# Re-tuned projection queue and tie-break seed in the list-scheduled hybrid attention kernel, with the deferred-issue hooks removed

A Trainium2 kernel in Tile, reviewed for correctness before it was run.

## The reference

~~~python
import jax, jax.numpy as jnp
from jax import lax
import numpy as np
D_MODEL = 1024
BATCH = 1
SEQ = 512
DEPTH = 1
CHUNK = 64
Q_BLOCK = 128
EPS = 1e-6
MLA_HEADS = 8
MLA_NOPE = 64
MLA_ROPE = 32
MLA_V = 64
MLA_Q_RANK = 384
MLA_KV_RANK = 256
ROPE_BASE = 10000.0
MLA_WIDTH = MLA_HEADS * MLA_V
DSA_HEADS = 8
DSA_HEAD_DIM = 64
DSA_WIDTH = DSA_HEADS * DSA_HEAD_DIM
IDX_HEADS = 8
IDX_DIM = 32
TOPK_MAX = 256
REL_BUCKETS = 32
REL_MAX_DIST = 128
IN_SPLITS = (MLA_Q_RANK, MLA_KV_RANK, MLA_ROPE, MLA_WIDTH,
             DSA_WIDTH, DSA_WIDTH, DSA_WIDTH, DSA_WIDTH,
             IDX_HEADS * IDX_DIM, IDX_DIM, IDX_HEADS,
             D_MODEL, D_MODEL)
IN_TOTAL = sum(IN_SPLITS)
kernel_name = 'hybrid_mla_dsa_gated_parallel'
def rmsnorm(x, g):
    xf = x.astype(jnp.float32)
    y = xf * lax.rsqrt(jnp.mean(xf * xf, axis=-1, keepdims=True) + EPS)
    return (y * g.astype(jnp.float32)).astype(x.dtype)
def rope(x, pos):
    half = x.shape[-1] // 2
    freqs = ROPE_BASE ** (-jnp.arange(half, dtype=jnp.float32) / half)
    ang = pos.astype(jnp.float32)[:, None] * freqs[None, :]
    cos = jnp.cos(ang)[None, :, None, :].astype(x.dtype)
    sin = jnp.sin(ang)[None, :, None, :].astype(x.dtype)
    x1, x2 = x[..., :half], x[..., half:]
    return jnp.concatenate([x1 * cos - x2 * sin, x1 * sin + x2 * cos], axis=-1)
def t5_bucket(rel):
    nb = REL_BUCKETS // 2
    max_exact = nb // 2
    ret = (rel > 0).astype(jnp.int32) * nb
    n = jnp.abs(rel)
    nf = jnp.maximum(n, 1).astype(jnp.float32)
    large = max_exact + (jnp.log(nf / max_exact) / np.log(REL_MAX_DIST / max_exact)
                         * (nb - max_exact)).astype(jnp.int32)
    large = jnp.minimum(large, nb - 1)
    return ret + jnp.where(n < max_exact, n, large)
def to_blocks(a):
    return jnp.moveaxis(a.reshape((a.shape[0], -1, Q_BLOCK) + a.shape[2:]), 1, 0)
def from_blocks(a):
    a = jnp.moveaxis(a, 0, 1)
    return a.reshape((a.shape[0], -1) + a.shape[3:])
def mla_attention(q_nope, q_pe, k_nope, k_pe, v, pos):
    scale = (MLA_NOPE + MLA_ROPE) ** -0.5
    key_chunk = pos // CHUNK
    def block(args):
        qn, qp, qpos = args
        logits = (jnp.einsum('bqhd,bkhd->bhqk', qn, k_nope)
                  + jnp.einsum('bqhr,bkr->bhqk', qp, k_pe))
        logits = logits.astype(jnp.float32) * scale
        mask = key_chunk[None, :] <= (qpos // CHUNK)[:, None]
        logits = jnp.where(mask[None, None], logits, -jnp.inf)
        p = jax.nn.softmax(logits, axis=-1).astype(v.dtype)
        return jnp.einsum('bhqk,bkhd->bqhd', p, v)
    out = lax.map(block, (to_blocks(q_nope), to_blocks(q_pe), pos.reshape(-1, Q_BLOCK)))
    return from_blocks(out)
def dsa_attention(q, k, v, q_idx, k_idx, w_idx, rel_bias, pos, topk):
    scale = DSA_HEAD_DIM ** -0.5
    key_chunk = pos // CHUNK
    gather = jax.vmap(lambda src, ids: src[ids])
    def block(args):
        qb, qi, wi, qpos = args
        qchunk = qpos // CHUNK
        s = jnp.einsum('bqhd,bkd->bqhk', qi, k_idx).astype(jnp.float32) * (IDX_DIM ** -0.5)
        score = jnp.einsum('bqhk,bqh->bqk', jax.nn.relu(s),
                           wi.astype(jnp.float32) * (IDX_HEADS ** -0.5))
        admissible = key_chunk[None, :] <= qchunk[:, None]
        score = jnp.where(admissible[None], score, -jnp.inf)
        _, idx = lax.top_k(score, topk)
        valid = (idx // CHUNK) <= qchunk[None, :, None]
        k_sel = gather(k, idx)
        v_sel = gather(v, idx)
        logits = jnp.einsum('bqhd,bqkhd->bhqk', qb, k_sel).astype(jnp.float32) * scale
        bias = rel_bias[t5_bucket(idx - qpos[None, :, None])]
        logits = logits + jnp.transpose(bias, (0, 3, 1, 2)).astype(jnp.float32)
        logits = jnp.where(valid[:, None], logits, -jnp.inf)
        p = jax.nn.softmax(logits, axis=-1).astype(v.dtype)
        return jnp.einsum('bhqk,bqkhd->bqhd', p, v_sel)
    out = lax.map(block, (to_blocks(q), to_blocks(q_idx), to_blocks(w_idx),
                          pos.reshape(-1, Q_BLOCK)))
    return from_blocks(out)
def setup_inputs(seed: int = 0) -> dict:
    key = jax.random.key(seed)
    ks = jax.random.split(key, 13)
    def dense(k, shape):
        return jax.random.normal(k, shape, jnp.float32) * shape[-2] ** -0.5
    def gain(k, shape):
        return 1.0 + 0.05 * jax.random.normal(k, shape, jnp.float32)
    return {
        'x': jax.random.normal(ks[0], (BATCH, SEQ, D_MODEL), jnp.float32),
        'norm_g': gain(ks[1], (DEPTH, D_MODEL)),
        'w_in': dense(ks[2], (DEPTH, D_MODEL, IN_TOTAL)),
        'g_q_lat': gain(ks[3], (DEPTH, MLA_Q_RANK)),
        'w_uq': dense(ks[4], (DEPTH, MLA_Q_RANK, MLA_HEADS * (MLA_NOPE + MLA_ROPE))),
        'g_kv_lat': gain(ks[5], (DEPTH, MLA_KV_RANK)),
        'w_ukv': dense(ks[6], (DEPTH, MLA_KV_RANK, MLA_HEADS * (MLA_NOPE + MLA_V))),
        'w_o_a': dense(ks[7], (DEPTH, MLA_WIDTH, D_MODEL)),
        'w_o_b': dense(ks[8], (DEPTH, DSA_WIDTH, D_MODEL)),
        'w_out': dense(ks[9], (DEPTH, D_MODEL, D_MODEL)),
        'rel_bias': 0.5 * jax.random.normal(ks[10], (REL_BUCKETS, DSA_HEADS), jnp.float32),
        'final_g': gain(ks[11], (D_MODEL,)),
    }
def reference(x, norm_g, w_in, g_q_lat, w_uq, g_kv_lat, w_ukv, w_o_a, w_o_b, w_out,
              rel_bias, final_g):
    B, S, _ = x.shape
    pos = jnp.arange(S, dtype=jnp.int32)
    topk = min(TOPK_MAX, S // 4)
    cuts = np.cumsum(IN_SPLITS)[:-1].tolist()
    for l in range(DEPTH):
        h = rmsnorm(x, norm_g[l])
        (q_lat, c_kv, k_rope, z_a, q_b, k_b, v_b, z_b,
         q_idx, k_idx, w_idx, gate_a, gate_b) = jnp.split(h @ w_in[l], cuts, axis=-1)
        q = (rmsnorm(q_lat, g_q_lat[l]) @ w_uq[l]).reshape(B, S, MLA_HEADS, MLA_NOPE + MLA_ROPE)
        q_nope, q_pe = q[..., :MLA_NOPE], rope(q[..., MLA_NOPE:], pos)
        kv = (rmsnorm(c_kv, g_kv_lat[l]) @ w_ukv[l]).reshape(B, S, MLA_HEADS, MLA_NOPE + MLA_V)
        k_nope, v_a = kv[..., :MLA_NOPE], kv[..., MLA_NOPE:]
        k_pe = rope(k_rope[:, :, None, :], pos)[:, :, 0, :]
        y_a = mla_attention(q_nope, q_pe, k_nope, k_pe, v_a, pos).reshape(B, S, MLA_WIDTH)
        y_a = y_a * jax.nn.silu(z_a)
        y_b = dsa_attention(q_b.reshape(B, S, DSA_HEADS, DSA_HEAD_DIM),
                            k_b.reshape(B, S, DSA_HEADS, DSA_HEAD_DIM),
                            v_b.reshape(B, S, DSA_HEADS, DSA_HEAD_DIM),
                            q_idx.reshape(B, S, IDX_HEADS, IDX_DIM), k_idx, w_idx,
                            rel_bias, pos, topk).reshape(B, S, DSA_WIDTH)
        y_b = y_b * jax.nn.silu(z_b)
        merged = (jax.nn.sigmoid(gate_a) * (y_a @ w_o_a[l])
                  + jax.nn.sigmoid(gate_b) * (y_b @ w_o_b[l]))
        x = x + merged @ w_out[l]
    return rmsnorm(x, final_g)
_drawn_inputs = setup_inputs
def setup_inputs(seed=0):
    import zlib
    import numpy as np
    out = dict(_drawn_inputs(seed))
    spreads = {}
    factors = {'norm_g': 4.559, 'g_q_lat': 8.0, 'g_kv_lat': 8.0, 'rel_bias': 3.131}
    for name, (base, spread) in spreads.items():
        noise = np.random.default_rng([zlib.crc32(name.encode()), seed]).standard_normal(out[name].shape)
        drawn = base * np.exp(spread * noise) if base else spread * noise
        out[name] = __import__('jax').numpy.asarray(drawn.astype(out[name].dtype))
    for name, factor in factors.items():
        out[name] = (out[name] * factor).astype(out[name].dtype)
    return out
~~~

## The kernel before

This version passed the check below.

Parts that the change does not touch are left out, as marked.

~~~python
import math
import random
from contextlib import ExitStack
import numpy as np
import concourse.bass as bass
import concourse.tile as tile
from concourse import mybir
from concourse._compat import with_exitstack
F32 = mybir.dt.float32
F32R = mybir.dt.float32r
BF16 = mybir.dt.bfloat16
AF = mybir.ActivationFunctionType
ALU = mybir.AluOpType
AX = mybir.AxisListType
ET = mybir.EngineType
P = 128
S = 512
D = 1024
NK = D // P
NT = S // P
QR, KVR, RD, NOPE, VD, HD = 384, 256, 32, 64, 64, 64
NH = 8
MW = NH * VD
CHUNK = 64
TOPK = 128
EPS = 1e-6
OFF_Q, OFF_KV, OFF_KR, OFF_ZA, OFF_QB, OFF_KB, OFF_VB, OFF_ZB = 0, 384, 640, 672, 1184, 1696, 2208, 2720
OFF_QI, OFF_KI, OFF_WI, OFF_GA, OFF_GB = 3232, 3488, 3520, 3528, 4552
NREL = 640
MASK = -1e30
FILL = -3.0e38
MARK = -3.4e38
NSLOT = 73
NRAW = 4
# ... lines 35 to 43 left out
class View:
# ... lines 45 to 54 left out
    def n(self):
# ... lines 56 to 58 left out
        return n
class Step:
    abias = 0.0
    late = 0.0
    moves = 0.0
    pair = False
    pbias = None
    def __init__(self, options, outs, ins):
        self.options, self.outs, self.ins = options, outs, ins
    def then(self, more):
        (eng, t, emit), = self.options
        self.options = [(eng, t, lambda: (emit(), more()))]
        return self
class Get:
# ... lines 73 to 77 left out
class Pool_:
    def __init__(self, bufs, fresh=None):
        self.free = list(bufs)
        self.used = {}
        self.fresh = fresh
    def give(self, req):
# ... lines 84 to 86 left out
        self.used[req.cls] = self.used.get(req.cls, 0) + 1
        b = self.free.pop(0)
        b.cls = req.cls
        b.home = self
        if self.fresh:
            b.tile, b.written = self.fresh(b, req.cls), False
        return b
def put(*bufs):
    for b in bufs:
        b.home.used[b.cls] -= 1
        b.home.free.append(b)
# ... lines 98 to 100 left out
class Flow:
    @staticmethod
    def lat(src, dst):
        if src == dst or src == "SP" or src is None:
            return 0.0
        if dst == "PE":
            return 0.26
        return {"PE": 0.2, "ACT": 0.15, "DVE": 0.16, "POOL": 0.08}[src]
    def __init__(self):
        self.free = {"PE": 0.6, "ACT": 0.6, "DVE": 0.6, "POOL": 0.6, "SP": 0.6}
        self.hw, self.dma, self.adma = 0.6, 0.0, 0.0
        self.pbias = -1.0
        self.port = 0.0
        self.threads = []
        self.draw = random.Random(DRAW)
    def spawn(self, gen, prio):
        t = Thread(gen, prio, self.draw.random() * NUDGE)
# ... lines 118 to 120 left out
    def advance(self, t, value):
        try:
            t.req = t.gen.send(value)
        except StopIteration:
            t.alive = False
            self.threads.remove(t)
    def settled(self, step, eng, start):
        s = start
# ... lines 129 to 133 left out
    def start(self, step, eng):
# ... lines 135 to 139 left out
        for b in step.outs:
            if not eng == b.by == "SP":
                s = max(s, b.w + self.lat(b.by, eng))
            for e, r in b.reads.items():
# ... lines 144 to 148 left out
    def run(self, stop=None):
        while self.threads:
# ... lines 151 to 165 left out
            for t in self.threads:
                if isinstance(t.req, Step):
                    for i, (eng, dur, emit) in enumerate(t.req.options):
                        s = self.start(t.req, eng)
                        key = ((self.settled(t.req, eng, s) if eng in SETTLE and s < math.inf else s) + BIAS * t.prio + t.nudge, t.prio)
                        if len(t.req.options) > 1:
                            fin = s + dur + {"POOL": self.pbias if t.req.pbias is None else t.req.pbias, "ACT": t.req.abias}.get(eng, 0.0)
                            cand = (fin, s, eng, dur, emit, key)
                        else:
                            cand = (0.0, s, eng, dur, emit, key)
                        if i == 0 or cand[0] < mine[0]:
                            mine = cand
                    if best is None or mine[5] < best[1][5]:
                        best = (t, mine)
            if best is None or best[1][1] == math.inf:
                raise RuntimeError("stuck: " + "; ".join(f"{t.gen.__name__}@{t.gen.gi_frame.f_lineno} {type(t.req).__name__} {getattr(t.req, 'cls', '')}" for t in self.threads))
            t, (_, s, eng, dur, emit, _) = best
            emit()
            step = t.req
            if eng == "SP":
                self.free["SP"] = s + 0.05
                self.hw = max(self.hw, s) + (0.65 if step.ins and step.outs else 0.475)
                self.dma = max(self.dma, self.hw + 0.65)
                self.dma += dur * (SLOW if self.dma < 7.3 else 1.0)
                end = self.dma + (2.2 if step.ins and step.outs else 1.0) + step.late
            else:
                self.free[eng] = end = s + dur
                if self.shares(step, eng):
                    self.port = end
                if step.moves and eng == "ACT":
                    self.adma = max(self.adma, end + (1.1 if end < 7.3 else 1.5)) + step.moves * (SLOW if end < 7.3 else 1.0)
                    end = self.adma + 1.0
                elif step.moves:
                    self.dma = max(self.dma, end + 1.0) + step.moves
                    end = self.dma + 1.0
            for b in step.ins:
                b.r = b.reads[eng] = max(b.r, end)
            for b in step.outs:
                b.w = max(b.w, end)
                b.written, b.by = True, eng
            self.advance(t, None)
RAW_LAG = {"DVE": 0.125, "POOL": 0.1, "ACT": 0.1}
BIAS = 0.01
NUDGE = 0.01
DRAW = 64
PSQUARE = -50
SETTLE = {'PE': {'DVE': 2.0, 'ACT': 2.0, 'POOL': 2.0, 'SP': 1.0}, 'SP': {'DVE': 1.0, 'ACT': 1.0, 'POOL': 1.0}}
TC_ARGS = {}
@with_exitstack
def tile_block(ctx: ExitStack, tc: tile.TileContext, a: dict, out: bass.AP, bias_dram: bass.AP):
    nc = tc.nc
    const = ctx.enter_context(tc.tile_pool(name="const", bufs=1))
    psum = ctx.enter_context(tc.tile_pool(name="psum", bufs=1, space=bass.MemoryType.PSUM))
    flow = Flow()
    run, spawn = flow.run, flow.spawn
    ctx.enter_context(tc.manual_schedule(engines={ET.PE, ET.DVE, ET.Activation, ET.Pool, ET.SP}))
    def fixed(name, shape, dt=F32):
        return Buf(const.tile(shape, dt, name=name), name)
    slots = ctx.enter_context(tc.tile_pool(name="slots", bufs=1, reuse_waits="tile"))
    rounded = {"w", "wo", "xg", "h", "qs", "th", "lat", "op", "qpe", "ph", "vv", "ys", "mg", "oh", "hs"}
    uid = [0]
    def fresh(b, cls):
        uid[0] += 1
        return slots.tile([P, S], F32R if cls in rounded else F32, tag=b.name, name=f"{b.name}_{cls}{uid[0]}", bufs=1)
    SB = Pool_([Buf(None, f"s{i}") for i in range(NSLOT)], fresh)
    RAW = Pool_([fixed(f"raw{i}", [P, 1024]) for i in range(NRAW)])
    VV = Pool_([fixed(f"vv{i}", [P, 4, NT, P], F32R) for i in range(2)])
    QHI = Pool_([fixed(f"qhi{i}", [P, S], F32R) for i in range(4)])
    SMALL = Pool_([fixed(f"sm{i}", [P, 8]) for i in range(16)])
    PS = Pool_([Buf(psum.tile([P, 512], F32, name=f"ps{i}"), f"ps{i}") for i in range(8)])
# ... lines 236 to 242 left out
    def sc(x):
        return x.ap if isinstance(x, View) else x
    def bufs(*vs):
        return [v.buf for v in vs if isinstance(v, View)]
    def act_opt(dst, src, func=AF.Copy, scale=None, bias=None, accum=None):
        t = (0.05 if in_ps(src) else 0.1) + 0.00083 * src.n + ((0.18 if in_ps(src) else 0.09) if accum is not None else 0) + (0.09 if isinstance(scale, View) else 0)
        def emit():
            if func == AF.Copy and scale is None:
                nc.scalar.copy(dst.ap, src.ap)
            else:
# ... lines 253 to 259 left out
                nc.scalar.activation(dst.ap, src.ap, func, **kw)
        return ("ACT", t, emit)
    def act(dst, src, func=AF.Copy, scale=None, bias=None, accum=None):
        step = Step([act_opt(dst, src, func, scale, bias, accum)], bufs(dst, accum), bufs(src, scale, bias))
        step.count = 2 if accum is not None else 1
        return step
# ... lines 266 to 268 left out
    def tt(dst, x, y, op, engs=("DVE",)):
        opts = []
        for e in engs:
            if e == "DVE":
                opts.append(("DVE", 0.07 + 0.00104 * x.n, lambda: nc.vector.tensor_tensor(dst.ap, x.ap, y.ap, op=op)))
            else:
                opts.append(("POOL", 0.15 + 0.0021 * x.n, lambda: nc.gpsimd.tensor_tensor(dst.ap, x.ap, y.ap, op=op)))
        step = Step(opts, bufs(dst), bufs(x, y))
        step.pair = not (in_ps(x) or in_ps(y))
        return step
    BOTH = ("DVE", "POOL")
    def stt(dst, x, s, y, op0, op1):
        step = Step([("DVE", (0.13 if isinstance(s, View) else 0.07) + 0.00104 * x.n,
                      lambda: nc.vector.scalar_tensor_tensor(dst.ap, x.ap, sc(s), y.ap, op0=op0, op1=op1))],
                    bufs(dst), bufs(x, s, y))
        step.pair = not (in_ps(x) or in_ps(y))
        return step
    def ts(dst, x, s1, s2, op0, op1=None):
        t = 0.1 + (0.00104 if in_ps(x) else 0.00052) * x.n
        kw = {} if op1 is None else {"op1": op1}
        step = Step([("DVE", t, lambda: nc.vector.tensor_scalar(dst.ap, x.ap, sc(s1), s2, op0, **kw))],
                    bufs(dst), bufs(x, s1))
        step.pair = not in_ps(x) and x.n > 8
        return step
    def scale_by(dst, x, s, engs=BOTH):
        opts = []
        for e in engs:
# ... lines 296 to 301 left out
            else:
                opts.append(act_opt(dst, x, AF.Copy, s))
        step = Step(opts, bufs(dst), bufs(x, s))
        step.pair = not in_ps(x)
        return step
    def small_pow(dst, src, mul):
        yield Step([("POOL", 0.17, lambda: nc.gpsimd.tensor_scalar(dst.ap, src.ap, mul, EPS, ALU.mult, ALU.add))],
                   bufs(dst), bufs(src))
        yield power(dst)
    def power(dst):
        w = dst.n
        return Step([("POOL", 0.3 + 0.17 * w,
                      lambda: nc.gpsimd.tensor_tensor(dst.ap, dst.ap, neghalf.tile[:, :w], op=ALU.pow))],
                    bufs(dst), bufs(dst))
    def lo_part(lo, x, hi, engs=BOTH):
        return tt(lo, x, hi.f, ALU.subtract, ("DVE",) if in_ps(x) else engs)
    def split_scaled(hi, lo, x, c):
        yield act(hi, x, AF.Copy, scale=c)
        yield stt(lo, x, c, hi.f, ALU.mult, ALU.subtract)
    def pe(time, outs, ins, emit, count=1):
        step = Step([("PE", time, emit)], bufs(*outs), bufs(*ins))
        step.count = count
        return step
    def mm(ps, pairs, start, stop, more=False):
        def emit():
            for i, (l, r) in enumerate(pairs):
                nc.tensor.matmul(ps.ap, l.ap, r.ap, start=start and i == 0, stop=stop and i == len(pairs) - 1, skip_group_check=more)
        t = len(pairs) * (0.0133 + pairs[0][1].n / 2400)
        return pe(t, [ps], [v for p in pairs for v in p], emit, len(pairs))
    def spans(columns):
        t, before = 0.0, S
        for n in columns:
            t += 0.11 if n <= P and before <= P else 0.0133 + n / 2400
            before = n
        return t
    def mm3(ps, w, x, start, stop, more=False):
        return mm(ps, [(w[0], x[0]), (w[0], x[1]), (w[1], x[0])], start, stop, more)
    def cut(pair, sl):
        return pair[0][:, sl], pair[1][:, sl]
    def turn(parts):
        def emit():
            for d, s in parts:
                nc.tensor.transpose(d.ap, s.ap, ident.tile)
        return pe(0.109 * len(parts), [d for d, _ in parts], [s for _, s in parts] + [ident.all], emit, len(parts))
    held = []
    def hold(n, emit):
        return lambda: held.append([n, emit])
    def passed():
        for x in list(held):
            x[0] -= 1
            if not x[0]:
                held.remove(x)
                x[1]()
    def dma(dst, src):
        d, s = (v.ap if isinstance(v, View) else v for v in (dst, src))
        n = 4
        for x in (dst.ap if isinstance(dst, View) else src.ap).shape:
            n *= x
        return Step([("SP", n / 360000.0, lambda: (nc.sync.dma_start(d, s), passed()))], bufs(dst), bufs(src))
    def pool_dma(dst, src):
        s = src.ap if isinstance(src, View) else src
        step = Step([("POOL", 1.03, lambda: nc.gpsimd.dma_start(dst.ap, s))], bufs(dst), bufs(src))
        step.moves = 4.0 * dst.n * dst.ap.shape[0] / 360000
        yield step
    def act_dma(dst, src):
        step = Step([("ACT", 0.41, lambda: nc.scalar.dma_start(dst.ap, src))], bufs(dst), [])
        step.moves = 4.0 * dst.n * dst.ap.shape[0] / 360000
        return step
    def act_move(dst, src):
        d = dst.ap if isinstance(dst, View) else dst
        step = Step([("ACT", 0.3, lambda: nc.scalar.dma_start(d, src.ap))], bufs(dst), bufs(src))
        step.moves = 4.0 * src.n * src.ap.shape[0] / 360000
        return step
    def backward(v):
        a = v.ap
        (row, col) = a.ap
        return View(v.buf, bass.AP(a.tensor, a.offset + (col[1] - 1) * col[0], [row, [-col[0], col[1]]]))
    def pool_dma_out(dst, src):
        step = Step([("POOL", 1.03, lambda: nc.gpsimd.dma_start(dst, src.ap))], [], bufs(src))
        step.moves = 4.0 * src.n * src.ap.shape[0] / 360000
        yield step
    def memset(eng, v, value):
        n = {"DVE": 0.01, "POOL": 0.03}[eng] + 0.0005 * v.n
        e = nc.vector if eng == "DVE" else nc.gpsimd
        return Step([(eng, n, lambda: e.memset(v.ap, value))], bufs(v), [])
    ident = fixed("ident", [P, P])
    normg = fixed("normg", [P, NK])
# ... lines 389 to 402 left out
    TOK = [slice(t * P, (t + 1) * P) for t in range(NT)]
    LO, HI = slice(0, 256), slice(256, 512)
    SCORED = slice(P, S)
    PIECES = (slice(256, S), slice(P, 256), slice(0, P))
    SWAP = [(k + 16) % 32 for k in range(32)]
# ... lines 408 to 421 left out
    def warm_up():
# ... lines 423 to 426 left out
        for i in range(NWARM):
            step = pe(WARM, [ps.all], [zeros.all], fill(256))
            if i == NWARM - 1:
                step.then(fill(256)).then(fill(256))
            yield step
        put(ps)
    def setup_pool():
# ... lines 434 to 443 left out
        yield act(kpe[0].all[64:68, :], raw.all[64:68, :])
        for q in list(QHI.free):
            yield from pool_dma(q.all.f[96:100, :], rounded_.all.f[0:4, :])
        put(raw, rounded_)
# ... lines 448 to 489 left out
    def square_sum(xn, dst):
        x = xn.all.f
        step = act(x, x, AF.Square, accum=dst.all)
        step.options.append(("DVE", 0.19 + 0.00104 * x.n, lambda: nc.vector.tensor_tensor_reduce(
            x.ap, x.ap, x.ap, op0=ALU.mult, op1=ALU.add, scale=1.0, scalar=0.0, accum_out=dst.tile)))
        step.pair = True
# ... lines 496 to 628 left out
    def normed(k):
# ... lines 630 to 635 left out
        yield act(hi.all, tmp.all.f)
        yield lo_part(lo.all, tmp.all.f, hi.all)
        put(tmp)
        hT[k] = (hi, lo)
    def rope(dst, src, rows):
        sw = yield slot("tmp", TCAP)
        yield Until(lambda: "rope" in done)
        yield Step([("DVE", 0.6, lambda: nc.vector.stream_shuffle(sw.all.f[rows].ap, src.ap, SWAP))],
                   [sw], bufs(src))
        yield tt(dst, src, ropec[rows], ALU.mult)
        yield tt(sw.all.f[rows], sw.all.f[rows], ropes[rows], ALU.mult, BOTH)
# ... lines 647 to 680 left out
    def take_qi(banks):
        for m in range(2):
# ... lines 683 to 688 left out
            yield act(th[:, SCORED], tmp.all.f[:, SCORED])
            yield lo_part(tl[:, SCORED], tmp.all.f[:, SCORED], th[:, SCORED])
            put(tmp)
            for j in range(4):
                q = yield slot("qs")
                for c, t in enumerate((th, tl, th)):
                    if c < QPOOL:
                        yield from pool_dma(q.all.f[32 * c : 32 * c + 32, SCORED], t.all.f[32 * j : 32 * j + 32, SCORED])
# ... lines 697 to 700 left out
    def take_kx(raw, users):
# ... lines 702 to 710 left out
        yield act(k[32:64, :], kx[0:32, :])
        yield lo_part(k[64:96, :], kx[0:32, :], k[0:32, :])
        ks.append(k)
        kr = yield slot("tmp", TCAP)
# ... lines 715 to 717 left out
        yield act(kpe[0][r, :], kr.all.f[r, :])
        yield lo_part(kpe[1][r, :], kr.all.f[r, :], kpe[0][r, :])
        put(kr)
        done.add("kpe")
    score_users = [NT - 1]
    def scores(i):
        n = P * (i + 1)
        work = mask[i]
        for h in range(NH):
            yield Until(lambda: h in qs and ks)
            ps = yield bank("lg")
            yield pe(0.005 + n / 2400, [ps.all], [qs[h].all, ks[0].all], lambda: nc.tensor.matmul(
                ps.tile[:, :n], qs[h].tile[:96, TOK[i]], ks[0].tile[:96, :n], start=True, stop=True))
            yield act(ps[:, :n], ps[:, :n], AF.Relu, scale=RD ** -0.5)
# ... lines 732 to 742 left out
    def topk(i):
        n = P * (i + 1)
        work = mask[i]
        for r in range(TOPK // 8):
            m8 = yield Get(SMALL)
            t = 0.07 + 0.00104 * n
            yield Step([("DVE", t, lambda: nc.vector.max(m8.tile, work.tile))], [m8], [work])
            yield Step([("DVE", t, lambda: nc.vector.match_replace(work.tile, m8.tile, work.tile, MARK))], [work], [m8])
            put(m8)
        yield ts(work.all, work.all, MARK, MASK, ALU.not_equal, ALU.mult)
# ... lines 753 to 755 left out
    def bias_table():
# ... lines 757 to 763 left out
            yield from pool_dma(raw.all[:64, :320], a["onehot"][:, 320 * c : 320 * c + 320])
            oh.append((yield slot("oh")))
            yield act(oh[c].all[:64, :320], raw.all[:64, :320])
            put(raw)
        toep = yield slot("tmp", TCAP)
        toep2 = yield slot("tmp", TCAP)
        for tp, o, c0, c1 in ((toep, oh[0], 0, 320), (toep2, oh[1], 320, 640)):
            ps = yield bank("pv")
            yield pe(0.14, [ps.all], [rbs.all, o.all], lambda: nc.tensor.matmul(
                ps.tile[:NH, :320], rbs.tile, o.tile[:64, :320], start=True, stop=True))
            yield act(tp.all.f[:NH, : c1 - c0], backward(ps[:NH, : c1 - c0]))
            put(ps)
            yield from pool_dma_out(bass.AP(bias_dram.tensor, NREL - c1, [[NREL, NH], [1, c1 - c0]]), tp.all.f[:NH, : c1 - c0])
        put(*oh, toep, toep2)
        done.add("bias")
    jobs = []
    sums_due = [SUMS_AT]
    class Job:
        def __init__(self, src, widths, body, cls="w", cap=None, prep=None):
            self.src, self.widths, self.body, self.raw, self.parts, self.cls, self.cap = src, widths, body, None, {}, cls, cap or WCAP
            self.prep = prep
            jobs.append(self)
    def fetcher():
        yield is_done("loads")
        for n, job in enumerate(jobs):
            raw = yield Get(RAW)
            dst = raw[:, : sum(job.widths)]
            if len(job.src.shape) == 3:
                dst = dst.re("p (b c) -> p b c", b=job.src.shape[1])
            step = dma(dst, job.src)
            if n in PASSED:
                step.options = [("SP", step.options[0][1], hold(PASSED[n], step.options[0][2]))]
            yield step
            job.raw = raw
    def splitter():
        for job in jobs:
            yield Until(lambda: job.raw is not None)
            if job.prep:
                if job.body:
                    yield from job.prep(job)
                else:
                    spawn(job.prep(job), 9)
                continue
            for p, w in enumerate(job.widths):
                o = sum(job.widths[:p])
                yield from split_w(job.raw[:, o : o + w], w, job.parts, p, job.cls, job.cap, p == len(job.widths) - 1)
    def multiplier():
        for job in jobs:
            if job.body:
                yield from job.body(job)
    def whole(pair):
        return pair[0].all, pair[1].all
    def proj(name, c, take, prio):
        def body(job):
            yield Until(lambda: 0 in job.parts and 0 in hT)
            ps = yield bank("mm")
# ... lines 820 to 830 left out
    def input_sums():
        yield Until(lambda: sums_due[0] in done)
        for k in range(4):
# ... lines 834 to 843 left out
            for i in range(2):
                hi = yield slot("hs")
                lo = yield slot("hs")
                yield act(hi.all, f[i].all.f)
                yield soon(lo_part(lo.all, f[i].all.f, hi.all))
                put(f[i])
                hs[k, i] = (hi, lo)
# ... lines 851 to 854 left out
    def proj2(first, second):
        parts, raws = {}, []
        def hold(job):
            raws.append(job.raw)
            yield Until(lambda: True)
        def split_t(n, x):
            hi = yield slot("w", PCAP)
            lo = yield slot("w", PCAP)
            yield act(hi.all, x)
            yield soon(lo_part(lo.all, x, hi.all))
            parts[n] = (hi, lo)
        def prep(job):
# ... lines 867 to 883 left out
            put(raws[0])
            yield from split_t(3, b22)
            put(raws[1])
        def times(n, ps, more=False):
            for k in range(4):
                yield Until(lambda: n in parts and (k, 0) in hs and (k, 1) in hs)
                yield mm3(ps[:, :256], cut(parts[n], slice(k * P, k * P + P)), side(n, k), k == 0 and not more, k == 3, more)
            put(*parts[n])
        def body(job):
            out = []
            for _ in range(2):
                out.append((yield slot("pair")))
            views = [o.all.f[:, c] for o in out for c in (LO, HI)]
            yield from seven(times, lambda ps: ps[:, :256], views[0], views[1], views[2], views[3], lambda: spawn(give(out), 3))
            pair_done()
        def give(out):
            for o, (name, c, take, prio) in zip(out, (first, second)):
                spawn(take(o), prio)
            return
            yield
        left[0] += 1
        pairs_left[0] += 1
        Job(a[first[0]][first[1]], [512, 512], None, prep=hold)
        Job(a[second[0]][second[1]], [512, 512], body, prep=prep)
    passed_by = []
    def seven(times, part, c11, c21, c12, c22, end):
        sums = set()
        def take(key, step, release=None):
            yield step
            if release:
                put(release)
            sums.add(key)
            if len(sums) == 7:
                end()
        def add(dst, ps, y):
            step = tt(dst, part(ps), y, ALU.add)
            return step.then(lambda: [passed_by.pop()() for _ in list(passed_by)])
        x = yield bank("mm")
        yield from times(1, x)
        spawn(take("1", act(c22, part(x))), 0)
        y = yield bank("mm")
        yield from times(6, y)
        yield Until(lambda: "1" in sums)
        spawn(take("u2", add(c12, y, c22)), 0)
        yield from times(2, x, True)
        spawn(take("c11", act(c11, part(x)), x), 0)
        yield Until(lambda: "u2" in sums)
        yield from times(7, y, True)
        spawn(take("u3", add(c21, y, c22), y), 0)
        z = yield bank("mm")
        yield from times(5, z)
        yield Until(lambda: "u3" in sums)
        spawn(take("c22", add(c22, z, c21)), 0)
        v = yield bank("mm")
        yield from times(4, v)
        yield Until(lambda: "c22" in sums)
        spawn(take("c21", add(c21, v, c21), v), 0)
        yield from times(3, z, True)
        spawn(take("c12", add(c12, z, c12), z), 0)
    def pair_done():
        hT_done()
# ... lines 945 to 949 left out
    def values2():
        parts, raws = {}, []
        def hold(job):
            raws.append(job.raw)
            yield Until(lambda: True)
        def split_t(n, x, release=None):
            r = []
            for i in range(2):
                hi = yield slot("w", PCAP)
                lo = yield slot("w", PCAP)
                yield act(hi.all, x[i])
                yield soon(lo_part(lo.all, x[i], hi.all))
                r.append((hi, lo))
            if release:
# ... lines 964 to 991 left out
                yield Until(lambda: n in parts and (k, 0) in hs and (k, 1) in hs)
                pair = parts[n][k // 2]
                w = cut(pair, slice(256 * (k % 2), 256 * (k % 2) + 256))
                x = side(n, k)
                for i in range(2):
                    yield mm3(ps[:, 256 * i : 256 * i + 256], cut(x, slice(i * P, i * P + P)), w, k == 0 and i == 0 and not more, k == 3 and i == 1, more)
                if k % 2:
                    put(*pair)
        def body(job):
            out = []
            for _ in range(4):
                out.append((yield slot("pair")))
            def end():
                for half in range(2):
                    spawn(take(half, out[2 * half : 2 * half + 2]), 8)
            yield from seven(times, lambda ps: ps.all, *(o.all.f for o in out), end)
            pair_done()
        def take(half, out):
            v = yield Get(VV)
            for u in range(2):
                dst = View(v, v.tile[:, :, 2 * u : 2 * u + 2, :].rearrange("p h t d -> p t h d"))
                src = out[u].all.f.re("p (t h d) -> p t h d", t=2, d=64)
                hi, lo = dst[:, :, :, 0:64], dst[:, :, :, 64:128]
                yield act(hi, src)
                step = lo_part(lo, src, hi)
                if half == 1 and u == 0:
                    step.options = [(e, t, lambda emit=emit: passed_by.append(emit)) for e, t, emit in step.options]
                yield step
                put(out[u])
            vv_users["b", half] = 4
            vv["b", half] = v
        left[0] += 1
        pairs_left[0] += 1
        for c in range(4):
            Job(a["w_vb"][c], [512, 512], body if c == 3 else None, prep=prep if c == 3 else hold)
    pairs_left = [0]
    waiting = []
    def in_pairs(item):
        waiting.append(item)
        if len(waiting) == 2:
            proj2(*waiting)
            waiting.clear()
    left = [0]
    def hT_done():
        left[0] -= 1
        if left[0] == 0:
            for pair in hT.values():
                put(*pair)
            done.add("projections")
    sig = {}
    def gate(name, c, how=proj):
        def take(ps):
# ... lines 1044 to 1077 left out
    def values(br, half):
# ... lines 1079 to 1081 left out
        def take(u):
# ... lines 1083 to 1090 left out
            yield act(hi, src)
            yield lo_part(lo, src, hi)
            put(ps)
            ready.append(u)
# ... lines 1095 to 1098 left out
        def body(chunk):
            def run(job):
# ... lines 1101 to 1105 left out
                for k in range(per * chunk, per * chunk + per):
                    part, o = divmod(k - per * chunk, 2)
                    yield Until(lambda: part in job.parts and (br == "b" or 3 + k in lat))
                    x = lat[3 + k] if br == "a" else hT[k]
                    w = cut(job.parts[part], slice(256 * o, 256 * o + 256))
                    for t in range(NT):
                        c = slice(256 * (t % 2), 256 * (t % 2) + 256)
                        yield mm3(banks[t // 2][:, c], cut(x, TOK[t]), w, k == 0 and t % 2 == 0, k == nk - 1 and t % 2 == 1)
                    if o == 1:
                        put(*job.parts[part])
                if chunk == chunks - 1:
                    for u in range(2):
# ... lines 1118 to 1130 left out
    SC_A = (NOPE + RD) ** -0.5
# ... lines 1132 to 1159 left out
    def mla_job(j):
        lat_users[0] += 1
        def take(ps, kind):
# ... lines 1163 to 1167 left out
            first, second = [hi, lo], []
            for part, t in enumerate((hi, lo)):
                if kind or part:
                    s = yield slot("op")
                else:
                    s = yield Get(QHI)
                yield dma(s.all.f[0:64, :], t.all.f[64:128, :])
                second.append(s)
                if not kind and not part:
                    s = yield Get(QHI)
                    yield dma(s.all.f[0:64, :], t.all.f[0:64, :])
                    first[0] = s
                    put(hi)
            yield is_done("rope", "kpe") if kind else Until(lambda: (2 * j + 1) // 4 in qpe)
            for b, pair in enumerate((first, second)):
                h = 2 * j + b
                pr = slice(32 * (h % 4), 32 * (h % 4) + 32)
# ... lines 1185 to 1206 left out
    LOCK = Pool_([Buf(None, "lock")])
    ya, yb = {}, {}
    def attend(br, h, probs, ready, prio):
# ... lines 1210 to 1237 left out
        for kts in ((0,), (1, 3), (2,)):
            seq = []
            for c in range(2):
                for kt in kts:
                    pt, src, dst = parts[kt]
                    seq.append((ps[:, dst], v4[:, kt, :], turned[pt][c][:, src]))
            def emit():
                for n, (o, v, p) in enumerate(seq):
                    nc.tensor.matmul(o.ap, v.ap, p.ap, start=kts[0] == 0 and n == 0, stop=kts[0] == 2 and n == 1, skip_group_check=len(kts) > 1)
# ... lines 1247 to 1302 left out
    def logits(ps, rows, parts):
        seq = []
        for n, (q, k) in enumerate(parts):
            for i in rows:
                seq.append((logits_of(ps, rows, i), q(i), k(P * (i + 1)), n == 0 and i == rows[0], n == len(parts) - 1))
        def emit():
            for o, q, k, start, stop in seq:
                nc.tensor.matmul(o.ap, q.ap, k.ap, start=start, stop=stop, skip_group_check=len(rows) > 1)
# ... lines 1311 to 1575 left out
    def scale_out(t):
# ... lines 1577 to 1590 left out
        def half_out(half, engs):
# ... lines 1592 to 1594 left out
            if t == 1 and half:
                yield Step([("ACT", 0.06, lambda: nc.scalar.dma_start(dst, x.ap))], [], bufs(x))
            else:
                yield dma(dst, x)
# ... lines 1599 to 1609 left out
    def output():
# ... lines 1611 to 1614 left out
        def keep_half(ps, dst, i, release):
            s = yield slot("part")
            yield act(s.all.f, ps.all, AF.Copy, scale=0.5)
            if release:
# ... lines 1619 to 1690 left out
    outs = [(p, c) for p, n in ((1, 2), (7, 4), (2, 2), (6, 2), (5, 4), (4, 2), (3, 2)) for c in range(n)]
    for item in QUEUE.split():
        kind, n = item[:2].lower(), item[2:]
        how = proj if item[0].islower() else lambda *tile: in_pairs(tile)
        if kind == "ga" or kind == "gb":
            gate("w_" + kind, int(n), how)
        elif kind == "za" or kind == "zb":
            silu2("w_" + kind, int(n), how)
        elif kind == "pe":
            qpe_job()
        elif kind == "ma":
            mla_job(int(n))
        elif item == "VB":
            values2()
        elif kind in ("va", "vb"):
            values(kind[1], int(n))
        elif kind == "sb":
            dsa_jobs(int(n), how)
        elif kind == "ou":
            out_job(*outs.pop(0))
    for m in range(2 * NK):
        branch_out("ab"[m // NK], m % NK)
        for _ in range(OUT_AT.count(m)):
            out_job(*outs.pop(0))
    for o in outs:
        out_job(*o)
# ... lines 1717 to 1739 left out
    spawn(input_sums(), PSUMS)
    spawn(fetch_gates(), 9)
    spawn(final_loads(), 20)
    spawn(output(), 15)
    run()
PSQ = 0.0
PSET = 0.0
NORM = ('DVE', 'POOL', 'ACT')
NORM_B = ('DVE', 'ACT')
NORM_BIAS = -0.5
GROUPS = ((0, 1, 2, 3),)
NWARM = 14
WARM = 0.22
XAT = 3
QPOOL = 1
PHCAP = 8
WCAP = 8
TCAP = 5
PTOPK = 15.0
PSCORE = 13.0
PFILL = 14.0
PHEAD = 4.0
OUT_AT = (0, 2, 4, 8, 10, 11, 13)
ORDER = ((2, 0), (1,), (3,))
QUEUE = 'ga0 ga1 pe ma0 va0 ga2 za0 ma1 va1 ga3 za1 ma2 ga4 za2 ma3 ga5 za3 sb0 zb0 ga6 ga7 sb1 VB GB0 GB1 sb2 zb1 GB2 GB3 sb3 zb2 GB4 GB5 ou zb3 gb6 ou gb7 ou'
LATE = 0.5
SLOW = 1.36
PSUMS = 8.0
PCAP = 10
PASSED = {7: 2, 8: 2, 9: 2, 10: 6}
SUMS_AT = ("a", 5)
AWAY = (0, 1, 2, 3, 4, 5, 6, 7)
def _shape_constants():
    half = RD // 2
    freqs = (np.float32(10000.0) ** (-np.arange(half, dtype=np.float32) / np.float32(half))).astype(np.float32)
    ang = np.arange(S, dtype=np.float32)[:, None] * freqs[None, :]
    cos, sin = np.cos(ang).T.astype(np.float32), np.sin(ang).T.astype(np.float32)
    ropec = np.tile(np.concatenate([cos, cos], 0), (4, 1))
    ropes = np.tile(np.concatenate([-sin, sin], 0), (4, 1))
    rel = np.arange(-511, NREL - 511)
    n = np.abs(rel)
    nf = np.maximum(n, 1).astype(np.float32)
    large = 8 + (np.log(nf / np.float32(8)) / np.float32(np.log(16)) * np.float32(8)).astype(np.int32)
    bucket = (rel > 0) * 16 + np.where(n < 8, n, np.minimum(large, 15))
    onehot = (np.arange(32)[:, None] == bucket[None, :]).astype(np.float32)
    tile_of, half = np.arange(S) // P, np.arange(S) % P // CHUNK
    rows = np.arange(NT)[:, None] == tile_of[None, :]
    chunk = np.stack([rows * (half == 0), rows * (half == 1) * np.float32(MASK)]).astype(np.float32)
    return {"ident": np.eye(P, dtype=np.float32), "ropec": ropec, "ropes": ropes,
            "onehot": np.concatenate([onehot, onehot]), "chunk": chunk}
def _pack(w, kper):
    k, c = w.shape
    return np.ascontiguousarray(w.reshape(k // (P * kper), kper, P, c).transpose(0, 2, 1, 3).reshape(-1, P, kper * c))
def _tiles(w):
# ... lines 1794 to 1826 left out
def kernel(**inputs):
# ... lines 1828 to 1831 left out
    aps = {k: nc.dram_tensor(k, v.shape, F32, kind="ExternalInput").ap() for k, v in arrays.items()}
    out = nc.dram_tensor("out", (S, D), F32, kind="ExternalOutput").ap()
    bias_dram = nc.dram_tensor("bias_scratch", (NH, P, NREL), F32, kind="Internal").ap()
# ... lines 1835 to 1839 left out
~~~

## The change

The kernel orders its own instructions with a Python cost model, `Flow`, so the order of the projection jobs and the random tie-breaks decide the schedule. This version drops the hand-placed hooks that modelled a step at one point and issued it later (`held`, `passed`, `PASSED`, `passed_by`). It adopts a new `QUEUE` and a new seed, `DRAW = 877`. The new queue also sends the last DSA query/key pair through the seven-product block multiplication (`SB3`), so that the PE does less work.

~~~diff
--- before.py
+++ after.py
@@ -206,9 +206,9 @@
             self.advance(t, None)
 RAW_LAG = {"DVE": 0.125, "POOL": 0.1, "ACT": 0.1}
 BIAS = 0.01
 NUDGE = 0.01
-DRAW = 64
+DRAW = 877
 PSQUARE = -50
 SETTLE = {'PE': {'DVE': 2.0, 'ACT': 2.0, 'POOL': 2.0, 'SP': 1.0}, 'SP': {'DVE': 1.0, 'ACT': 1.0, 'POOL': 1.0}}
 TC_ARGS = {}
 @with_exitstack
@@ -342,23 +342,14 @@
         def emit():
             for d, s in parts:
                 nc.tensor.transpose(d.ap, s.ap, ident.tile)
         return pe(0.109 * len(parts), [d for d, _ in parts], [s for _, s in parts] + [ident.all], emit, len(parts))
-    held = []
-    def hold(n, emit):
-        return lambda: held.append([n, emit])
-    def passed():
-        for x in list(held):
-            x[0] -= 1
-            if not x[0]:
-                held.remove(x)
-                x[1]()
     def dma(dst, src):
         d, s = (v.ap if isinstance(v, View) else v for v in (dst, src))
         n = 4
         for x in (dst.ap if isinstance(dst, View) else src.ap).shape:
             n *= x
-        return Step([("SP", n / 360000.0, lambda: (nc.sync.dma_start(d, s), passed()))], bufs(dst), bufs(src))
+        return Step([("SP", n / 360000.0, lambda: nc.sync.dma_start(d, s))], bufs(dst), bufs(src))
     def pool_dma(dst, src):
         s = src.ap if isinstance(src, View) else src
         step = Step([("POOL", 1.03, lambda: nc.gpsimd.dma_start(dst.ap, s))], bufs(dst), bufs(src))
         step.moves = 4.0 * dst.n * dst.ap.shape[0] / 360000
@@ -784,16 +775,14 @@
             self.prep = prep
             jobs.append(self)
     def fetcher():
         yield is_done("loads")
-        for n, job in enumerate(jobs):
+        for job in jobs:
             raw = yield Get(RAW)
             dst = raw[:, : sum(job.widths)]
             if len(job.src.shape) == 3:
                 dst = dst.re("p (b c) -> p b c", b=job.src.shape[1])
             step = dma(dst, job.src)
-            if n in PASSED:
-                step.options = [("SP", step.options[0][1], hold(PASSED[n], step.options[0][2]))]
             yield step
             job.raw = raw
     def splitter():
         for job in jobs:
@@ -904,9 +893,8 @@
         left[0] += 1
         pairs_left[0] += 1
         Job(a[first[0]][first[1]], [512, 512], None, prep=hold)
         Job(a[second[0]][second[1]], [512, 512], body, prep=prep)
-    passed_by = []
     def seven(times, part, c11, c21, c12, c22, end):
         sums = set()
         def take(key, step, release=None):
             yield step
@@ -915,10 +903,9 @@
             sums.add(key)
             if len(sums) == 7:
                 end()
         def add(dst, ps, y):
-            step = tt(dst, part(ps), y, ALU.add)
-            return step.then(lambda: [passed_by.pop()() for _ in list(passed_by)])
+            return tt(dst, part(ps), y, ALU.add)
         x = yield bank("mm")
         yield from times(1, x)
         spawn(take("1", act(c22, part(x))), 0)
         y = yield bank("mm")
@@ -1012,12 +999,9 @@
                 dst = View(v, v.tile[:, :, 2 * u : 2 * u + 2, :].rearrange("p h t d -> p t h d"))
                 src = out[u].all.f.re("p (t h d) -> p t h d", t=2, d=64)
                 hi, lo = dst[:, :, :, 0:64], dst[:, :, :, 64:128]
                 yield act(hi, src)
-                step = lo_part(lo, src, hi)
-                if half == 1 and u == 0:
-                    step.options = [(e, t, lambda emit=emit: passed_by.append(emit)) for e, t, emit in step.options]
-                yield step
+                yield lo_part(lo, src, hi)
                 put(out[u])
             vv_users["b", half] = 4
             vv["b", half] = v
         left[0] += 1
@@ -1760,14 +1744,13 @@
 PFILL = 14.0
 PHEAD = 4.0
 OUT_AT = (0, 2, 4, 8, 10, 11, 13)
 ORDER = ((2, 0), (1,), (3,))
-QUEUE = 'ga0 ga1 pe ma0 va0 ga2 za0 ma1 va1 ga3 za1 ma2 ga4 za2 ma3 ga5 za3 sb0 zb0 ga6 ga7 sb1 VB GB0 GB1 sb2 zb1 GB2 GB3 sb3 zb2 GB4 GB5 ou zb3 gb6 ou gb7 ou'
+QUEUE = 'ga0 za0 ma1 pe va1 ma0 ga1 ga2 za3 ma2 ga3 va0 ga4 za1 ma3 ga5 za2 sb0 zb1 sb1 zb0 zb2 VB ga6 ga7 GB0 GB1 ou sb2 GB2 GB3 SB3 GB4 GB5 gb6 zb3 gb7 ou ou'
 LATE = 0.5
 SLOW = 1.36
 PSUMS = 8.0
 PCAP = 10
-PASSED = {7: 2, 8: 2, 9: 2, 10: 6}
 SUMS_AT = ("a", 5)
 AWAY = (0, 1, 2, 3, 4, 5, 6, 7)
 def _shape_constants():
     half = RD // 2
~~~

## The check

The check is the build for the chip, then a run in the instruction-level simulator with its race detector on. The run must end, and the outputs must be finite and agree with the reference within bounds. The ways it can end:

A. it passes
B. a data race: two accesses to the same memory (SBUF, PSUM or DRAM) that nothing orders, a PSUM bank conflict among them
C. a semaphore race: a wait that different increments can meet, or an increment or clear that is not ordered with a wait and can change what the wait sees
D. deadlock or hang: instructions wait on each other for ever, whether the build finds the cycle, the simulator stops, or the run times out
E. NaN or inf turns up in an output or on the way
F. wrong values: finite, but they differ from the reference by more than the check allows
G. a read of memory that was never written or still holds another tile's data, or an access out of bounds
H. the build refuses the kernel: no space, an operand or instruction that the hardware rules do not allow, or a check of the builder such as low-precision accumulation
I. the chip stops the program with an error

## The review, before the run

**Removed hooks.** Before, `hold` and `passed_by.append(emit)` let a step count as finished in `Flow` while its instruction was issued later. Now `dma` issues directly, `fetcher` yields an ordinary step, `add` is a plain `tt`, and `values2.take` yields `lo_part` at once. Each `put` after these steps therefore follows the real instruction. The `hold` functions inside `proj2` and `values2` are local and stay defined. `Step.then` is still used by `warm_up`. No visible use of a deleted name remains.

**Cross-engine order.** `run` issues one step at a time, and only when its inputs are marked written. The program order is thus one valid serial order, and each engine's stream is a part of it. A different seed gives another such order. Tile derives the waits, so a new seed alone should open neither a race nor a wait cycle. A resource deadlock would appear while building, as `RuntimeError("stuck: ...")`.

**Queue contents.**
- ga0–7 are all present, and gb0–7 appear as GB0–GB5, gb6 and gb7.
- za0–3, zb0–3, ma0–3, va0–1, sb0–3, pe and VB each appear once.
- There are three `ou`, as before, so the 18 entries of `outs` are consumed by the same code.

**Pairing.** `in_pairs` fires at two waiting tiles. GB0+GB1 and GB2+GB3 close before SB3. SB3 should supply its query and key tiles, which close together, and then GB4+GB5 follow. Nothing stays in `waiting` if `dsa_jobs` calls `how` twice. `left` and `pairs_left` rise at construction, before `run()`, so the fifth paired job (VB, three GB, SB3) delays the release of the shared sums correctly.

**QHI, four buffers.** ma1 and ma0 take two each, so ma2's query part must wait. Heads 0–3 need va0, which now stands after ma2. This is the likeliest cycle. It is open only if the multiplier blocks inside ma2. `take` appears to be a spawned thread that copies out of its bank before `Get(QHI)`, so ga3 and va0 can still run.

**QHI rows 96–99.** They are filled once by `for q in list(QHI.free)`. A buffer taken before that line would keep NaN there. ma1 now stands third, but it needs the normalised latents, which come well after this early setup.

**qpe.** ma1 precedes `pe`. Its thread waits on `Until(lambda: (2 * j + 1) // 4 in qpe)`, and `pe` is the next job, so the wait can be met.

**VV, two buffers.** va1 and va0 fill both. The two VB halves wait until four heads of each have finished. Those heads do not need VB, so there is no cycle.

**RAW and slots.** VB still wants all four RAW buffers, after earlier jobs release theirs. An earlier `ou` holds output-weight slots longer. `Pool_` accounts for this, and it could only show up as a stuck build.

**PSUM.** `seven` is unchanged in its bank use: banks x, y and z chain accumulation with `more`, and each chained product waits for the key of its bank's earlier reader in `sums`. The SB3 outputs have the same [128, 512] shape as GB outputs.

**SB3 input type.** `take` now receives an SBUF slot of class "pair", which is plain F32, instead of a PSUM bank. A DVE instruction with two SBUF inputs in different quadrants would be refused, as the Trainium skill's VectorE page states. That needs a half-tile shift inside an elementwise step. The visible head moves use DMA instead, and `dsa_jobs` already accepted `how`.

**Numerics.** Top-k uses the index projections, which SB3 does not touch. Queries and keys of magnitude about 4.6 keep the three-product hi/lo split. Even several-fold growth of an error near 1e-6 relative moves a logit by roughly 1e-4. VB and the paired gates already use this method.

**Least trust:** the unseen `take` inside `dsa_jobs` under `SB3`, then the QHI wait of ma2.

A 79%, B 3%, C 1%, D 6%, E 1%, F 4%, G 2%, H 3%, I 1%.

Forecast: A.

## The result

The version passed the check. It also gave the right result on a Trainium2 chip.

## An earlier try

An earlier version of this change deadlocked:

~~~text
DeadlockException: Deadlock detected!
Tile s5_w477_2905 (needed by I-2918, InstTensorCopy from kernel.py::251) is waiting for a slot of tag 's5' of pool 'slots' (bufs=1); all of that tag's slots are held by s5_pair429_2530.
If the tiles on a line above must be live at the same time, raise bufs= for their tag or give some of them another tag.
  line 1835, in kernel: with tile.TileContext(nc, **TC_ARGS) as tc:
~~~

From that version to this one:

~~~diff
--- before.py
+++ after.py
@@ -337,33 +337,24 @@
     def mm3(ps, w, x, start, stop, more=False):
         return mm(ps, [(w[0], x[0]), (w[0], x[1]), (w[1], x[0])], start, stop, more)
     def cut(pair, sl):
         return pair[0][:, sl], pair[1][:, sl]
     def turn(parts):
         def emit():
             for d, s in parts:
                 nc.tensor.transpose(d.ap, s.ap, ident.tile)
         return pe(0.109 * len(parts), [d for d, _ in parts], [s for _, s in parts] + [ident.all], emit, len(parts))
-    held = []
-    def hold(n, emit):
-        return lambda: held.append([n, emit])
-    def passed():
-        for x in list(held):
-            x[0] -= 1
-            if not x[0]:
-                held.remove(x)
-                x[1]()
     def dma(dst, src):
         d, s = (v.ap if isinstance(v, View) else v for v in (dst, src))
         n = 4
         for x in (dst.ap if isinstance(dst, View) else src.ap).shape:
             n *= x
-        return Step([("SP", n / 360000.0, lambda: (nc.sync.dma_start(d, s), passed()))], bufs(dst), bufs(src))
+        return Step([("SP", n / 360000.0, lambda: nc.sync.dma_start(d, s))], bufs(dst), bufs(src))
     def pool_dma(dst, src):
         s = src.ap if isinstance(src, View) else src
         step = Step([("POOL", 1.03, lambda: nc.gpsimd.dma_start(dst.ap, s))], bufs(dst), bufs(src))
         step.moves = 4.0 * dst.n * dst.ap.shape[0] / 360000
         yield step
     def act_dma(dst, src):
         step = Step([("ACT", 0.41, lambda: nc.scalar.dma_start(dst.ap, src))], bufs(dst), [])
         step.moves = 4.0 * dst.n * dst.ap.shape[0] / 360000
         return step
@@ -779,26 +770,24 @@
     jobs = []
     sums_due = [SUMS_AT]
     class Job:
         def __init__(self, src, widths, body, cls="w", cap=None, prep=None):
             self.src, self.widths, self.body, self.raw, self.parts, self.cls, self.cap = src, widths, body, None, {}, cls, cap or WCAP
             self.prep = prep
             jobs.append(self)
     def fetcher():
         yield is_done("loads")
-        for n, job in enumerate(jobs):
+        for job in jobs:
             raw = yield Get(RAW)
             dst = raw[:, : sum(job.widths)]
             if len(job.src.shape) == 3:
                 dst = dst.re("p (b c) -> p b c", b=job.src.shape[1])
             step = dma(dst, job.src)
-            if n in PASSED:
-                step.options = [("SP", step.options[0][1], hold(PASSED[n], step.options[0][2]))]
             yield step
             job.raw = raw
     def splitter():
         for job in jobs:
             yield Until(lambda: job.raw is not None)
             if job.prep:
                 if job.body:
                     yield from job.prep(job)
                 else:
@@ -899,31 +888,29 @@
         def give(out):
             for o, (name, c, take, prio) in zip(out, (first, second)):
                 spawn(take(o), prio)
             return
             yield
         left[0] += 1
         pairs_left[0] += 1
         Job(a[first[0]][first[1]], [512, 512], None, prep=hold)
         Job(a[second[0]][second[1]], [512, 512], body, prep=prep)
-    passed_by = []
     def seven(times, part, c11, c21, c12, c22, end):
         sums = set()
         def take(key, step, release=None):
             yield step
             if release:
                 put(release)
             sums.add(key)
             if len(sums) == 7:
                 end()
         def add(dst, ps, y):
-            step = tt(dst, part(ps), y, ALU.add)
-            return step.then(lambda: [passed_by.pop()() for _ in list(passed_by)])
+            return tt(dst, part(ps), y, ALU.add)
         x = yield bank("mm")
         yield from times(1, x)
         spawn(take("1", act(c22, part(x))), 0)
         y = yield bank("mm")
         yield from times(6, y)
         yield Until(lambda: "1" in sums)
         spawn(take("u2", add(c12, y, c22)), 0)
         yield from times(2, x, True)
         spawn(take("c11", act(c11, part(x)), x), 0)
@@ -1007,22 +994,19 @@
             yield from seven(times, lambda ps: ps.all, *(o.all.f for o in out), end)
             pair_done()
         def take(half, out):
             v = yield Get(VV)
             for u in range(2):
                 dst = View(v, v.tile[:, :, 2 * u : 2 * u + 2, :].rearrange("p h t d -> p t h d"))
                 src = out[u].all.f.re("p (t h d) -> p t h d", t=2, d=64)
                 hi, lo = dst[:, :, :, 0:64], dst[:, :, :, 64:128]
                 yield act(hi, src)
-                step = lo_part(lo, src, hi)
-                if half == 1 and u == 0:
-                    step.options = [(e, t, lambda emit=emit: passed_by.append(emit)) for e, t, emit in step.options]
-                yield step
+                yield lo_part(lo, src, hi)
                 put(out[u])
             vv_users["b", half] = 4
             vv["b", half] = v
         left[0] += 1
         pairs_left[0] += 1
         for c in range(4):
             Job(a["w_vb"][c], [512, 512], body if c == 3 else None, prep=prep if c == 3 else hold)
     pairs_left = [0]
     waiting = []
@@ -1760,19 +1744,18 @@
 PFILL = 14.0
 PHEAD = 4.0
 OUT_AT = (0, 2, 4, 8, 10, 11, 13)
 ORDER = ((2, 0), (1,), (3,))
 QUEUE = 'ga0 za0 ma1 pe va1 ma0 ga1 ga2 za3 ma2 ga3 va0 ga4 za1 ma3 ga5 za2 sb0 zb1 sb1 zb0 zb2 VB ga6 ga7 GB0 GB1 ou sb2 GB2 GB3 SB3 GB4 GB5 gb6 zb3 gb7 ou ou'
 LATE = 0.5
 SLOW = 1.36
 PSUMS = 8.0
 PCAP = 10
-PASSED = {7: 2, 8: 2, 9: 2, 10: 6}
 SUMS_AT = ("a", 5)
 AWAY = (0, 1, 2, 3, 4, 5, 6, 7)
 def _shape_constants():
     half = RD // 2
     freqs = (np.float32(10000.0) ** (-np.arange(half, dtype=np.float32) / np.float32(half))).astype(np.float32)
     ang = np.arange(S, dtype=np.float32)[:, None] * freqs[None, :]
     cos, sin = np.cos(ang).T.astype(np.float32), np.sin(ang).T.astype(np.float32)
     ropec = np.tile(np.concatenate([cos, cos], 0), (4, 1))
     ropes = np.tile(np.concatenate([-sin, sin], 0), (4, 1))
~~~

## Which parts matter

Each of these was run through the same check:

- the change without its part at lines 210 to 210 (from `DRAW = 64`) of the kernel before: passed the check
- the change without its part at lines 346 to 360 (from `held = []`) of the kernel before: passed the check

## Why

**What the runs decide.** The earlier try already had the new `QUEUE` and `DRAW = 877`, since neither appears as a changed line in the diff between the two versions. It differed only in keeping the hooks, and it deadlocked. Removing the hooks therefore cured the deadlock. With the seed put back to 64 the version still passes, so the result does not hang on `DRAW`. Keeping the `held` helpers also passes. That run says little, because `fetcher` no longer calls the outer `hold`, so `held` stays empty and `passed()` does nothing.

**The riskiest place: slots of `values2`.** In `take` the order is now `yield lo_part(lo, src, hi)`, then `put(out[u])`. `put` frees the buffer only after its last reader has been issued, so the next tile of that tag comes later in the code. The accesses that Tile's release of the old tile waits for then come before the new tile's first write in the code.

With the hooks, for `half == 1 and u == 0`, the step's emit was only `passed_by.append(emit)`. `Flow` counted the read as done and `put` returned the slot. The real `lo_part` came only after the next `add` of some `seven`. `end()` runs when all seven sums of VB are in, so VB's own adds were already past. The earliest add that could still come is `u2` of the GB0/GB1 pair; a late `Get(VV)` in `take` would make it a later one. The old queue has `VB GB0 GB1`; the new one has `VB ga6 ga7 GB0 GB1`. Two more projections, with their "w" slots, now lie in between.

**The message, in code order.** First comes the holder, `s5_pair429_2530`, a "pair" tile. After it comes the waiter, `s5_w477_2905`, first written by I-2918 at line 251, which is `nc.scalar.copy`. The only shown read of a "pair" slot that could be issued after the slot was given away is the deferred `lo_part`, so it would come third. The copy waits for the pair tile's release, and the release waits for that read. The read was issued behind an add such as `u2`, which comes after `Until(lambda: "1" in sums)` and needs an ACT copy and PE products of later weights. If the read ran on the DVE behind that add, and what the add needs depends on I-2918 or stands behind it on ACT, the cycle closes. `lo_part` could also be given to POOL, and the engine taken is not shown. This reading is inferred: the message does not name the missing reader, nor does it tie that pair tile to VB.

**Same model, other issue order.** The shown hooks did not alter a step's engine, time, `ins` or `outs`. By the shown code, `Flow` would take the same decisions with and without them; only the place of issue changes.

**RAW.** `yield step` now issues the load before `job.raw = raw` lets the splitter read. `PASSED` was keyed by job number, and the new queue renumbers the jobs. What its `hold` alone would do under this queue was not run.

**PSUM in `seven`.** Bank x is read as a partial sum by `act(c22, part(x))`, then extended by `times(2, x, True)`, with start only for `k == 0 and not more`. The Trainium skill's PSUM page allows a synchronised read in the middle of a group. Dropping `Until(lambda: "u2" in sums)` could let `times(7, y, True)` be issued before the add, which would then read one product too many (not run).

**QHI and SB3.** `ma1` before `ma0` and `va0` after `ma2` fit in four QHI buffers, and `SB3` through `in_pairs` gives right values. Only the passing runs show this; most of those lines are left out.

**Not settled.** The two hook families, `held` and `passed_by`, were taken out of use together; no run kept just one of them at work. No run isolates `SB3` or the place of `ga6 ga7`.

## On a chip

The version also gave the right result on a Trainium2 chip, so that question is closed as far as the reported result goes. The number of chip runs and the time taken are not shown. A simulator pass alone would have left open whether the mid-group reads in `seven` hold on silicon; the PSUM page of the skill says a synchronised one does.

## The review in hindsight

The forecast was right. The step that decided it is in the first paragraph: "Each `put` after these steps therefore follows the real instruction." The earlier try bears it out, since the same queue and seed with the hooks kept did deadlock. The review also held that a new seed alone should open no wait cycle, and the run with `DRAW = 64` agrees.

One statement, about where a deadlock could show, rests on the hooks being gone and does not hold with them. The review wrote that a resource deadlock "would appear while building, as `RuntimeError("stuck: ...")`", and of the slots that "`Pool_` accounts for this". `Pool_` only counts what `Flow` believes has been issued. The earlier try got through `Flow` and was refused by Tile with `DeadlockException`. The review's own sentence about `put` is what closes that second route, but the slot paragraph does not use it.

It also did not compare the neighbours of `VB` in the two queues, so it did not notice that the hooks conflict with the new order and seed, a conflict that their removal ended. Its least-trusted places, SB3's `take` and the QHI wait, gave no trouble in the check.

## What to carry to other kernels

Where a Python allocator hands out slots, check that each free comes after the real issue of the last reader or writer, not after a modelled one. A hook that defers an instruction to "the next" event of some kind is tied to the job order, so review it again whenever the queue changes. A scheduler's own "stuck" check does not replace Tile's slot check, for the two can see different orders. When a helper is left in but nothing calls it any more, a passing run with it says nothing about the hook in use.
